# A change to a kernel

A Trainium2 kernel in raw Bass. Each change is traced through the code before it is run; then its result is given, and at the end why.

## The inputs

From the reference program:

~~~python
D_MODEL = 1024
BATCH = 1
SEQ = 512
DEPTH = 1
POOL_WIDTH = 512
POOL_WINDOWS = (2, 4, 8, 16)
POOL_GROUPS = 4
POOL_GROUP_DIM = POOL_WIDTH // POOL_GROUPS
SGU_WIDTH = 512
SGU_CHUNK = 128
SGU_HEADS = 4
SGU_HEAD_DIM = SGU_WIDTH // SGU_HEADS
SSM_WIDTH = 512
SSM_GROUP_DIM = 16
SSM_GROUPS = SSM_WIDTH // SSM_GROUP_DIM
SSM_STATE = 64
N_BRANCHES = 3
BRANCH_WIDTH = 512
IN_COLS = POOL_WIDTH + 2 * SGU_WIDTH + SSM_WIDTH + N_BRANCHES * D_MODEL
N_GROUPS = 4
EXPERTS_PER_GROUP = 8
N_EXPERTS = N_GROUPS * EXPERTS_PER_GROUP
EXPERT_TOP_K = 2
D_EXPERT = D_MODEL // 2
EPS = 1e-6
kernel_name = "hybrid_pool_sgu_s5_hmoe"
F32 = jnp.float32
~~~

The reference program's inputs, by name, type and shape:

~~~text
x: float32 [1, 512, 1024]
norm_mix_g: float32 [1, 1024]
w_in: float32 [1, 1024, 5120]
b_gate: float32 [1, 3072]
pool_w: float32 [1, 4, 128, 128]
pool_scale: float32 [1, 512]
sgu_ln_g: float32 [1, 512]
sgu_ln_b: float32 [1, 512]
sgu_w: float32 [1, 4, 128, 128]
sgu_b: float32 [1, 4, 128]
ssm_a_re: float32 [1, 32, 64]
ssm_a_im: float32 [1, 32, 64]
ssm_log_dt: float32 [1, 32]
ssm_b_re: float32 [1, 32, 64, 16]
ssm_b_im: float32 [1, 32, 64, 16]
ssm_c_re: float32 [1, 32, 16, 64]
ssm_c_im: float32 [1, 32, 16, 64]
ssm_d: float32 [1, 512]
glu_w: float32 [1, 512, 512]
glu_b: float32 [1, 512]
w_branch: float32 [1, 3, 512, 1024]
w_out: float32 [1, 1024, 1024]
norm_ffn_g: float32 [1, 1024]
router_group_w: float32 [1, 1024, 4]
router_group_b: float32 [1, 4]
router_expert_w: float32 [1, 1024, 32]
router_expert_b: float32 [1, 32]
exp_w_gate: float32 [1, 32, 1024, 512]
exp_w_up: float32 [1, 32, 1024, 512]
exp_w_down: float32 [1, 32, 512, 1024]
norm_final_g: float32 [1024]
~~~

## The kernel

This version passes the check below. Parts that the changes do not touch are left out, as marked.

~~~python
from contextlib import ExitStack
import math
import numpy as np
# ... lines 4 to 9 stand in the diff
ACT = mybir.ActivationFunctionType
X = mybir.AxisListType.X
P = 128
T = 512
NT = T // P
D = 1024
KD = D // P
W = 512
MW = W // P
EPS = 1e-6
G = 32
Q = G // 2
S = 64
CH = 16
J = 8
NC = T // J
# ... lines 26 to 29 left out
NOV = 2 * T // CAP - 2
NB = 2 * NE + NOV
# ... lines 32 to 54 stand in the diff
            g += [("rt", i - 1, 0), ("rt", i - 1, 1), ("lg", i - 1)]
    g += [("rt", NT - 1, 0), ("rt", NT - 1, 1), ("lg", NT - 1), "pos", "tok"]
    return {name: (i % 8, i // 8 + 1) for i, name in enumerate(g)}
class Steps:
    def __init__(self, eng, sem):
        self.eng, self.sem, self.n = eng, sem, 0
    def mark(self, ins):
        self.n += 1
        ins.then_inc(self.sem, 1)
    def wait(self):
        self.eng.wait_ge(self.sem, self.n)
    def then(self, ins):
        self.mark(ins)
        self.wait()
def trunk(nc, x, norm_mix_g, w_in, b_gate, pool_w, pool_scale, sgu_ln_g, sgu_ln_b, sgu_w, sgu_b,
# ... lines 70 to 78 left out
    with ExitStack() as ctx:
        ctx.enter_context(nc.allow_non_contiguous_dma(reason="small parameter vectors"))
        def sb(name, shape, dt=F32):
            return ctx.enter_context(nc.sbuf_tensor(name, shape, dt))
# ... lines 83 to 88 stand in the diff
        ab = sb("ab", [P, 2048])
        ub = sb("ub", [P, 2048])
# ... lines 91 to 101 stand in the diff
        pwrev = sb("pwrev", [P, 2, J, Q])
        icnt = sb("icnt", [P, 16])
        cols = sb("cols", [P, 64])
        stat = sb("stat", [P, 64])
        mean_var = sb("mean_var", [P, 2 * NT])
# ... lines 107 to 118 left out
        BG, GB, PSC, DSK, GMX, GFF, GFX = 0, 24, 28, 32, 36, 44, 52
        x3 = xb[:].rearrange("p (i d) -> p i d", i=NT)
        toep = xb[:].rearrange("p (g n) -> p g n", g=G)
        hT = hb[:].rearrange("p (k t) -> p k t", k=KD)
        A = ab[:].rearrange("p (m t) -> p m t", m=MW)
        U = ub[:].rearrange("p (m t) -> p m t", m=MW)
        C = cb[:].rearrange("p (m t) -> p m t", m=MW)
        V = vb[:].rearrange("p (m t) -> p m t", m=MW)
        M = mb[:].rearrange("p (k t) -> p k t", k=KD)
        slot_k = [ring[:, s].rearrange("p (k n) -> p k n", k=KD) for s in range(6)]
        slot_h = [ring[:, s].rearrange("p (k n) -> p k n", k=KF) for s in range(6)]
        spare = ring[:, 2:5].rearrange("p s n -> p (s n)")
        NCP = Q * (J + 1) * CH
        cp_re = spare[:, 0:NCP].rearrange("p (q j c) -> p q j c", q=Q, j=J + 1)
        cp_im = spare[:, NCP:2 * NCP].rearrange("p (q j c) -> p q j c", q=Q, j=J + 1)
# ... lines 134 to 141 left out
        u8v = u8.rearrange("p (g c) -> p g c", g=G)
        y8v = y8.rearrange("p (g c) -> p g c", g=G)
        yT = u8.rearrange("p (m t) -> p m t", m=MW)
        st_re = st[:, 0:Q * NC].rearrange("p (q c) -> p q c", q=Q)
        st_im = st[:, Q * NC:2 * Q * NC].rearrange("p (q c) -> p q c", q=Q)
# ... lines 147 to 153 left out
        gluw = mb[:, 2048:4096].rearrange("p (k n) -> p k n", k=MW)
# ... lines 155 to 161 left out
        wb_slot = [ring[:, 5, 2048 * i:2048 * (i + 1)].rearrange("p (k n) -> p k n", k=MW) for i in range(2)]
        rw = vb[:, 0:KD * 36].rearrange("p (k n) -> p k n", k=KD)
        sig = [vb[:, 512 + 512 * i:1024 + 512 * i] for i in range(2)]
# ... lines 165 to 174 left out
        eps = stat[:, 60:61]
# ... lines 176 to 199 left out
        x_in = [sem(f"x_in{i}") for i in range(NT)]
        params_in, consts_in, b_in = sem("params_in"), sem("consts_in"), sem("b_in")
        win_in = [sem(f"win_in{s}") for s in range(2)]
        wb_in = [sem(f"wb_in{s}") for s in range(2)]
        glu_in, router_in = sem("glu_in"), sem("router_in")
        x_again = sem("x_again")
        xc_stored, u8_in, y_stored, yT_in, ker_in = (sem(n) for n in ("xc_stored", "u8_in", "y_stored", "yT_in", "ker_in"))
# ... lines 207 to 219 stand in the diff
        onehot_ready, exp_in, exp_out, exp2_in, exp2_out = (sem(n) for n in ("onehot_ready", "exp_in", "exp_out", "exp2_in", "exp2_out"))
# ... lines 221 to 228 stand in the diff
        def per_side(name):
            return [sem(f"{name}{b}") for b in range(2)]
        ew_in = [{k: sem(f"{k}_weights_in{b}") for k in KINDS} for b in range(2)]
        done = [{k: sem(f"{k}_done{b}") for k in KINDS} for b in range(2)]
        xg_in, xt_full, xgT_ready, silu_ready = per_side("xg_in"), per_side("xt_full"), per_side("xgT_ready"), per_side("silu_ready")
        act_ready, at_full, actT_ready = per_side("act_ready"), per_side("at_full"), per_side("actT_ready")
# ... lines 235 to 243 stand in the diff
         ov_res_stored) = (sem("ov_" + n) for n in ("xg_in", "xt_full", "xgT_ready", "silu_ready", "act_ready",
                                                    "at_full", "actT_ready", "res_ready", "res_stored"))
        def full(eng, name):
            b, n = place[name]
            eng.wait_ge(bank_full[b], n)
            return ps[:, b]
        def taken(eng, name):
            b, n = place[name]
            eng.wait_ge(bank_out[b], n)
        def out_of(name):
            return bank_out[place[name][0]]
        block = ctx.enter_context(nc.Block())
        EW = ({"gate": 2, "up": 3, "down": 4}, {"gate": 5, "up": 0, "down": 1})
# ... lines 257 to 264 left out
        def weights(eng, b, kind, e, signal):
            src = w_src[kind][e] if isinstance(e, int) else w_src[kind][bass.ds(e, 1)]
            dst = ring[:, EW[b][kind]]
            if kind == "down":
                dst = slot_h[EW[b][kind]]
                if not isinstance(e, int):
                    src = src.rearrange("e p k n -> p (e k) n")
            elif not isinstance(e, int):
                src = src.rearrange("e p n -> (e p) n")
# ... lines 274 to 280 stand in the diff
            return t
        def hidden(b, kind, bank):
            w = slot_k[EW[b][kind]]
            for k in range(KD):
# ... lines 285 to 305 left out
        def second_of(eng, e):
            at = [second[0:1, c, e:e + 1] if isinstance(e, int) else second[0:1, c, bass.ds(e, 1)] for c in range(2)]
            return eng.value_load(at[0], min_val=0, max_val=1), eng.value_load(at[1], min_val=0, max_val=NE)
        def each_over(eng, body):
# ... lines 310 to 312 left out
            with eng.Fori(1, NOV) as o_:
                with eng.If(n > o_):
# ... lines 315 to 324 stand in the diff
                weights(sp, 1, kind, 1, ew_in[1][kind])
            for s in range(2):
                sp.wait_ge(h2_stored[s], 16 * 2)
            full(sp, ("rt", NT - 1, 1))
            sp.dma_start(hb[:, 0:D], norm_final_g.rearrange("(a d) -> a d", a=1).to_broadcast((P, D))).then_inc(gfin_in, 16)
            sp.wait_ge(ov_ready, 1)
# ... lines 331 to 337 stand in the diff
                    for kind in KINDS:
# ... lines 339 to 354 left out
        def experts_tensor(pe):
# ... lines 356 to 361 left out
            def turn(i, first):
                for b in range(2):
# ... lines 364 to 378 left out
                    with pe.If(flag > 0):
# ... lines 380 to 385 left out
                        turn_act(b).then_inc(at2_full, 1)
# ... lines 387 to 393 stand in the diff
            def over(o_, first):
# ... lines 395 to 468 left out
        def experts_scalar(act):
# ... lines 470 to 476 left out
            def turn(i, first):
                for b in range(2):
# ... lines 479 to 485 left out
                    with act.If(flag > 0):
                        act.wait_ge(done2["gate"], before + 1)
                        nc.scalar.activation(silu[b], ps[:, B_GATE, 0:HALF], ACT.Silu).then_inc(silu2_ready, 1)
# ... lines 489 to 495 stand in the diff
                turn(i, False)
# ... lines 497 to 508 left out
            for i in range(NT):
# ... lines 510 to 512 left out
                nc.scalar.activation(stat[:, 20 + i:21 + i], stat[:, 16 + i:17 + i], ACT.Sqrt, scale=1.0 / D,
                                     bias=eps).then_inc(std3_ready, 1)
        def gather_rows(dst, table_, idx, signal):
            nc.gpsimd.indirect_dma_start(dst, None, table_, bass.IndirectOffsetOnAxis(ap=idx, axis=0)).then_inc(signal, 16)
        def experts_gpsimd(gp):
            gp.wait_ge(idx_ready, 1)
            for s in range(2):
                gp.wait_ge(h2_stored[s], 16 * 2)
            def fetch(e, b, count, signal, copied, side):
# ... lines 522 to 535 stand in the diff
            with gp.Fori(1, TURNS) as i:
                for b in range(2):
                    fetch_second(i * 2 + (b - 2))
                    gp.wait_ge(xt_full[b], i)
# ... lines 540 to 545 left out
            def over(o_, first):
                if not first:
                    gp.wait_ge(ov_xt_full, o_)
                fetch(o_ + 2 * NE, 0, o_ + 1, ov_xg_in, ov_idx_copied, 2)
            n = each_over(gp, over)
            gp.wait_ge(results_stored, 1)
            for b in range(2):
# ... lines 553 to 559 stand in the diff
                for c in range(2):
# ... lines 561 to 563 left out
        def _(sp):
# ... lines 565 to 568 left out
            for r, c in enumerate((ssm_c_re, ssm_c_im)):
                for t in range(2):
                    sp.dma_start(c_nat[r][:, t].rearrange("p (two s) -> p two s", two=2),
                                 c[0].rearrange("(two t q) c s -> t (q c) two s", two=2, t=2)[t]).then_inc(params_in, 16)
            sp.dma_start(sgw_nat, sgu_w[0].rearrange("h t s -> t h s")).then_inc(params_in, 16)
            for i in range(NT):
                sp.dma_start(x3[:, i], x[0, i * P:(i + 1) * P, :]).then_inc(x_in[i], 16)
            def load_win(n, last=None):
                if last:
# ... lines 578 to 586 stand in the diff
            for r, b in enumerate((ssm_b_re, ssm_b_im)):
                for two in range(2):
                    sp.dma_start(b_raw[r][two * S:(two + 1) * S],
                                 b[0, two * Q:(two + 1) * Q].rearrange("q s c -> s q c")).then_inc(b_in, 16)
            load_win(0)
            load_win(1)
            sp.dma_start(cols[:, BG:BG + 24], b_gate[0].rearrange("(k p) -> p k", p=P)).then_inc(consts_in, 16)
# ... lines 594 to 605 stand in the diff
            sp.wait_ge(xc_stored, 16)
# ... lines 607 to 613 stand in the diff
            for r in range(0, n_rows, 4 * P):
                n = min(4 * P, n_rows - r)
                sp.dma_start(res_d[NE * CAP + r:NE * CAP + r + n, :].rearrange("(p r) d -> p (r d)", r=4),
                             xb[0:n // 4, :]).then_inc(over_zero, 16)
            sp.wait_ge(over_zero, 16 * ((n_rows + 4 * P - 1) // (4 * P)))
            for i in range(J):
# ... lines 620 to 645 stand in the diff
            def start(name):
                b, n = place[name]
                if n > 1:
                    pe.wait_ge(bank_out[b], n - 1)
                return ps[:, b]
            def end(name, ins):
                ins.then_inc(bank_full[place[name][0]], 1)
            def turn(name, ins_, ready=None):
                bank, at = start(name), 0
# ... lines 655 to 659 left out
            def product(name, pairs, cols_=512):
                bank = start(name)
                for i, (lhs, rhs) in enumerate(pairs):
                    t = nc.tensor.matmul(bank[0:lhs.shape[1], 0:cols_], lhs, rhs, start=i == 0, stop=i == len(pairs) - 1)
                end(name, t)
# ... lines 665 to 671 left out
            for i in range(NT):
                pe.wait_ge(xn_ready, i + 1)
                for h in range(2):
                    turn(("x", i, h), [x3[:, i, (4 * h + k) * P:(4 * h + k + 1) * P] for k in range(4)])
            taken(pe, ("x", NT - 1, 1))
            def channels(tag, n):
                pe.wait_ge(win_in[n % 2], 16 * (n // 2 + 1))
# ... lines 679 to 687 stand in the diff
                    turn(("bt", r, i), [bt_pre[r][:, q].rearrange("p j c -> p (j c)") for q in range(4 * i, 4 * i + 4)])
            pe.wait_ge(cp_ready, 1)
            for i in range(8):
                bank = start(("k", i))
                for g in range(4 * i, 4 * i + 4):
                    rows, q = slice(S * (g // Q), S * (g // Q + 1)), g % Q
                    o_ = bank[0:CH, P * (g % 4):P * (g % 4 + 1)]
# ... lines 695 to 701 stand in the diff
                for r in range(2):
                    bank = start(("bu", h, r))
                    for q in range(8 * h, 8 * h + 8):
                        for two in range(2):
# ... lines 706 to 712 stand in the diff
                product(("py", m), [(poolw[:, m], A[:, m])])
            pe.wait_ge(vn_ready, NT)
            pe.wait_ge(consts_made, 1)
            for h in range(4):
                bank = start(("sg", h))
                for n in range(NT):
# ... lines 719 to 754 stand in the diff
            def route(i):
# ... lines 756 to 769 left out
            bank = start("pos")
# ... lines 771 to 776 left out
            end("pos", t)
            pe.wait_ge(tok_in, 16)
            turn("tok", [tok_rows])
# ... lines 780 to 786 stand in the diff
            copy_out("ct", ub[:, 1024:1536])
            taken(act, "par")
# ... lines 789 to 795 left out
            nc.scalar.activation(stat[:, 4:8], stat[:, 0:4], ACT.Sqrt, scale=1.0 / D, bias=eps).then_inc(std_ready, 1)
            act.wait_ge(angle_ready, 1)
            nc.scalar.activation(c_("e1"), c_("r"), ACT.Exp).then_inc(act_prm, 1)
            nc.scalar.activation(c_("rho"), c_("r"), ACT.Exp, scale=float(J)).then_inc(act_prm, 1)
# ... lines 800 to 853 stand in the diff
                act.wait_ge(ssq2_ready, i + 1)
                nc.scalar.activation(stat[:, 12 + i:13 + i], stat[:, 8 + i:9 + i], ACT.Sqrt, scale=1.0 / D,
                                     bias=eps).then_inc(std2_ready, 1)
# ... lines 857 to 862 left out
        def _(v):
            vv = nc.vector
            step = Steps(v, dve_step)
            then, mark = step.then, step.mark
            def mul(o_, a, b):
                return vv.tensor_tensor(o_, a, b, ALU.mult)
            def add(o_, a, b):
                return vv.tensor_tensor(o_, a, b, ALU.add)
# ... lines 871 to 958 left out
            for n in range(3):
                dst = 1 if src != 1 else 2
# ... lines 961 to 966 left out
            while n < NC:
                k = (P, Q, n)
                cmul(tab_c[:, :, n:2 * n], tab_s[:, :, n:2 * n], (tab_c[:, :, 0:n], tab_s[:, :, 0:n]),
                     [z.unsqueeze(2).to_broadcast(k) for z in ph[src]], tt[:, :, 0:n])
                n *= 2
                if n < NC:
# ... lines 973 to 991 stand in the diff
                b_re = full(v, ("bu", h, 0)).rearrange("p (q c) -> p q c", q=8)
                b_im = full(v, ("bu", h, 1)).rearrange("p (q c) -> p q c", q=8)
                mark(mul(rot[0], b_re, tab_c[:, qs]))
                mark(mul(rot[1], b_im, tab_s[:, qs]))
                then(mul(rot[2], b_re, tab_s[:, qs]))
                vv.tensor_tensor(st_re[:, qs], rot[0], rot[1], ALU.add).then_inc(out_of(("bu", h, 0)), 1)
                taken(v, ("bu", h, 0))
                then(mul(rot[0], b_im, tab_c[:, qs]))
                vv.tensor_tensor(st_im[:, qs], rot[0], rot[2], ALU.subtract).then_inc(out_of(("bu", h, 1)), 1)
# ... lines 1001 to 1006 left out
            for h in range(2):
# ... lines 1008 to 1011 left out
                then(mul(r2, st_re[:, qs, c0], tab_s[:, qs, c0]))
                then(sub(st_re[:, qs, 1:NC], r0, r1))
                then(mul(r0, st_im[:, qs, c0], tab_c[:, qs, c0]))
# ... lines 1015 to 1055 stand in the diff
                    name = ("o", i, h)
                    dst = x3[:, i, W * h:W * (h + 1)]
                    vv.tensor_tensor(dst, dst, full(v, name), ALU.add).then_inc(out_of(name), 1)
# ... lines 1059 to 1127 left out
            then(vv.tensor_scalar(R["base"], R["base"], float(NE * CAP - CAP), None, ALU.add))
# ... lines 1129 to 1152 left out
        def _(gp):
# ... lines 1154 to 1177 left out
            for m in range(MW):
# ... lines 1179 to 1187 left out
                mark(g.tensor_tensor(w_[:, PAD:PAD + wide], w_[:, PAD:PAD + wide], icnt[:, 0:wide], ALU.mult))
# ... lines 1189 to 1195 stand in the diff
                            pattern=[[1, P]], channel_multiplier=-1).then_inc(masks_ready, 1)
            for i in range(NT):
                gp.wait_ge(h2_ready, i + 1)
                gp.dma_start(h2_d[i * P:(i + 1) * P, :], h2n[i % 2]).then_inc(h2_stored[i % 2], 16)
            gp.wait_ge(tok_zero, 16)
            gp.wait_ge(rows_ready, 1)
# ... lines 1202 to 1226 left out
~~~

## The check

Each version is built for the chip and then run in the instruction-level simulator with its race detector on. The run must end, and the outputs must be finite and agree with the reference within bounds. A version can fail by a data race, a semaphore race, a deadlock, NaN or inf, wrong values, a read of memory that it has not written, or a refusal by the build. The simulator fills memory that was never written with NaN and refuses most reads of bytes that still belong to an earlier tile.

## Change 1, to the kernel above

~~~diff
--- before.py
+++ after.py
@@ -4,6 +4,7 @@
 import concourse.bass as bass
 from concourse import mybir
 F32 = mybir.dt.float32
+F32R = mybir.dt.float32r
 I32 = mybir.dt.int32
 U32 = mybir.dt.uint32
 ALU = mybir.AluOpType
@@ -32,23 +33,21 @@
 BIG = 3.0e38
 MAGIC = 12582912.0
 C_SSM, C_V, C_POOL, C_U = 1536, 1024, 0, 512
-GATE_STEPS = [(half, k) for half in range(2) for k in range(3)]
-WIN_COLS = [C_SSM, C_V, C_POOL, C_U] + [2048 + k * D + half * W for half, k in GATE_STEPS]
+GATE_STEPS = [(half, k) for k in range(3) for half in range(2)]
+WIN_COLS = [C_SSM, C_POOL, C_U, C_V] + [2048 + k * D + half * W for half, k in GATE_STEPS]
 PRM = ["are", "aim", "ldt", "dt", "r", "th", "n", "n2", "t1", "t2", "t3", "thr", "nhalf", "s", "c", "cosm1",
        "cos", "sin", "e1", "rho", "tanh", "one_m", "inv", "em1", "nr", "ni", "m2", "wr", "wi",
        "cr1", "ci1", "cr2", "ci2", "ab"]
 def psum_groups():
     g = ["par", "ct", "wst"]
     g += [("x", i, h) for i in range(NT) for h in range(2)]
-    g += [("c", m) for m in range(MW)] + [("v", i) for i in range(NT)]
+    g += [("c", m) for m in range(MW)] + [("a", m) for m in range(MW)]
     g += [("bt", r, i) for r in range(2) for i in range(4)] + [("k", i) for i in range(8)]
-    g += [("a", m) for m in range(MW)] + [("bu", h, r) for h in range(2) for r in range(2)]
-    g += [("u", m) for m in range(MW)] + [("py", m) for m in range(MW)] + [("sg", h) for h in range(4)]
-    g += [("y", i) for i in range(4)]
+    g += [("bu", h, r) for h in range(2) for r in range(2)] + [("u", m) for m in range(MW)]
+    g += [("y", i) for i in range(4)] + [("v", i) for i in range(NT)] + [("gl", m) for m in range(MW)]
+    g += [("py", m) for m in range(MW)] + [("sg", h) for h in range(4)]
     for n in range(len(GATE_STEPS)):
         g += [f for m in range(MW) for f in (("gt", n, m), ("br", n, m))]
-        if n == 1:
-            g += [("gl", m) for m in range(MW)]
     for i in range(NT):
         g += [("o", i, 0), ("o", i, 1)]
         if i >= 1:
@@ -83,6 +82,7 @@
         def sem(name):
             return ctx.enter_context(nc.semaphore(name))
         ps = ctx.enter_context(nc.psum_tensor("ps", [P, 8, 512], F32))
+        base = (nc.sbuf_base + 31) // 32 * 32
         ring = sb("ring", [P, 6, 4096])
         xb = sb("xb", [P, 4096])
         hb = sb("hb", [P, 4096])
@@ -91,11 +91,22 @@
         cb = sb("cb", [P, 2048])
         vb = sb("vb", [P, 2048])
         mb = sb("mb", [P, 4096])
+        late = sb("late", [P, 2048])
+        lng = late[:, 0:W]
+        lnb = late[:, W:2 * W]
+        wst = late[:, 2 * W:3 * W].rearrange("p (h t) -> p h t", h=4)
+        poolw = late[:, 3 * W:4 * W].rearrange("p (g d) -> p g d", g=4)
         ident = sb("ident", [P, P])
-        lng = sb("lng", [P, W])
-        lnb = sb("lnb", [P, W])
-        wst = sb("wst", [P, 4, P])
-        poolw = sb("poolw", [P, 4, P])
+        def overlaid(name, shape, floats):
+            return nc.alloc_sbuf_tensor_at(name, shape, F32R, offset=base + 4 * floats)
+        O_X, O_H, O_A, O_U, O_C = (4096 * 6 + d for d in (0, 4096, 8192, 10240, 12288))
+        O_LATE = 4096 * 6 + 8192 + 4 * 2048 + 4096
+        h_hi, h_lo = overlaid("h_hi", [P, KD, T], O_X), overlaid("h_lo", [P, KD, T], O_H)
+        y_hi = overlaid("y_hi", [P, MW, T], O_LATE)
+        y_lo = [overlaid(f"y_lo{k}", [P, MW, T], at) for k, at in enumerate((O_A, O_U, O_C))]
+        SW = W // 2
+        wg_hi, wg_lo, wb_hi, wb_lo = ([overlaid(f"{n}{s}", [P, k, SW], 4096 * 2 + 6144 * s + at) for s in range(2)]
+                                      for n, k, at in (("wg_hi", KD, 0), ("wg_lo", KD, 2048), ("wb_hi", MW, 4096), ("wb_lo", MW, 5120)))
         prm = sb("prm", [P, len(PRM), Q])
         pw_re = sb("pw_re", [P, J + 1, Q])
         pw_im = sb("pw_im", [P, J + 1, Q])
@@ -207,13 +218,15 @@
         bank_full = [sem(f"bank_full{b}") for b in range(8)]
         bank_out = [sem(f"bank_out{b}") for b in range(8)]
         ident_ready, sgw_masked, ldt_spread, consts_made = (sem(n) for n in ("ident_ready", "sgw_masked", "ldt_spread", "consts_made"))
-        gp_step, dve_step, act_step = sem("gp_step"), sem("dve_step"), sem("act_step")
+        gp_step, dve_step = sem("gp_step"), sem("dve_step")
         ssq_ready, std_ready, xn_ready = sem("ssq_ready"), sem("std_ready"), sem("xn_ready")
         dt_ready, angle_ready, act_prm = sem("dt_ready"), sem("angle_ready"), sem("act_prm")
-        bbar_ready, cp_ready, btpre_ready = sem("bbar_ready"), sem("cp_ready"), sem("btpre_ready")
+        cp_ready, btpre_ready = sem("cp_ready"), sem("btpre_ready")
         var_ready, vstd_ready, vn_ready = sem("var_ready"), sem("vstd_ready"), sem("vn_ready")
-        toep_zero, diff_ready, st_ready, tables_ready = sem("toep_zero"), sem("diff_ready"), sem("st_ready"), sem("tables_ready")
-        ych_ready, yg_ready, glsig_ready, yc_ready = sem("ych_ready"), sem("yg_ready"), sem("glsig_ready"), sem("yc_ready")
+        toep_zero, diff_ready, st_ready = sem("toep_zero"), sem("diff_ready"), sem("st_ready")
+        ych_ready, yg_ready, yc_ready = sem("ych_ready"), sem("yg_ready"), sem("yc_ready")
+        h_hi_ready, h_lo_ready, w_hi_ready, w_lo_ready, y_hi_ready, y_lo_ready = (
+            sem(n) for n in ("h_hi_ready", "h_lo_ready", "w_hi_ready", "w_lo_ready", "y_hi_ready", "y_lo_ready"))
         merge_mul, merge_done, masks_ready = sem("merge_mul"), sem("merge_done"), sem("masks_ready")
         ssq2_ready, std2_ready, h2_ready = sem("ssq2_ready"), sem("std2_ready"), sem("h2_ready")
         h2_stored = [sem(f"h2_stored{i}") for i in range(2)]
@@ -221,8 +234,9 @@
         tok_zero, rows_ready, tok_scattered, tok_in = sem("tok_zero"), sem("rows_ready"), sem("tok_scattered"), sem("tok_in")
         out_stored, gfin_in, sums_ready, ssq3_ready, std3_ready, outrow_ready = (
             sem(n) for n in ("out_stored", "gfin_in", "sums_ready", "ssq3_ready", "std3_ready", "outrow_ready"))
-        over_zero, sp_passed = sem("over_zero"), sem("sp_passed")
-        fin_step, pe_passed, gp_passed = sem("fin_step"), sem("pe_passed"), sem("gp_passed")
+        over_zero = sem("over_zero")
+        fin_step = sem("fin_step")
+        passed = sem("passed")
         picked = [sem(f"picked{i}") for i in range(2)]
         idx_ready, ov_ready, idx_copied, ov_idx_copied = (sem(n) for n in ("idx_ready", "ov_ready", "idx_copied", "ov_idx_copied"))
         KINDS = ("gate", "up", "down")
@@ -235,9 +249,9 @@
         res_ready, res_stored = per_side("res_ready"), per_side("res_stored")
         done2 = {k: sem(f"second_{k}_done") for k in KINDS}
         (xg2_in, xt2_full, xgT2_ready, silu2_ready, act2_ready, at2_full, actT2_ready, res2_ready, res2_stored,
-         idx2_copied, act_passed, results_stored) = (
+         idx2_copied, results_stored) = (
             sem("second_" + n) for n in ("xg_in", "xt_full", "xgT_ready", "silu_ready", "act_ready", "at_full",
-                                         "actT_ready", "res_ready", "res_stored", "idx_copied", "act_passed",
+                                         "actT_ready", "res_ready", "res_stored", "idx_copied",
                                          "results_stored"))
         ov_w, ov_done = sem("ov_weights_in"), {k: sem(f"ov_{k}_done") for k in KINDS}
         (ov_xg_in, ov_xt_full, ov_xgT_ready, ov_silu_ready, ov_act_ready, ov_at_full, ov_actT_ready, ov_res_ready,
@@ -274,7 +288,7 @@
             eng.dma_start(dst, src).then_inc(signal, 16)
         xg2, res2 = vb[0:CAP, 0:D], cb[:, 1536:2048]
         def turn_x(pe, rows):
-            pe.sem_inc(pe_passed, 1)
+            pe.sem_inc(passed, 1)
             v = rows.rearrange("t (p k) -> t k p", k=KD)
             for k in range(KD):
                 t = nc.tensor.transpose(xt_bank[:, k], v[:, k], ident[0:CAP, 0:CAP])
@@ -315,10 +329,9 @@
                     body(o_, False)
             return n
         def experts_sync(sp):
-            sp.wait_ge(yc_ready, MW)
+            full(sp, ("br", 5, MW - 1))
             for kind in KINDS:
                 weights(sp, 0, kind, 0, ew_in[0][kind])
-            full(sp, ("br", 5, MW - 1))
             weights(sp, 1, "gate", 1, ew_in[1]["gate"])
             full(sp, ("o", NT - 1, 1))
             for kind in ("up", "down"):
@@ -331,7 +344,7 @@
             def second_through(b, e):
                 flag, before = second_of(sp, e)
                 sp.wait_ge(done2["down"], flag + before + 1)
-                sp.sem_inc(sp_passed, 1)
+                sp.sem_inc(passed, 1)
             with sp.Fori(1, TURNS) as i:
                 for b in range(2):
                     second_through(b, i * 2 + (b - 2))
@@ -387,7 +400,7 @@
                         pe.wait_ge(actT2_ready, before + 1)
                         down(b, B_RES2).then_inc(done2["down"], 1)
                         pe.wait_ge(res2_ready, before + 1)
-                        pe.sem_inc(pe_passed, 1)
+                        pe.sem_inc(passed, 1)
             turn(0, True)
             with pe.Fori(1, TURNS) as i:
                 turn(i, False)
@@ -489,7 +502,7 @@
                         results(res2, B_RES2, i * 2 + (b + NE), done2["down"], before + 2, res2_ready, before + 1,
                                 res2_stored, None)
                         act.wait_ge(res2_stored, before * 32 + 32)
-                        act.sem_inc(act_passed, 1)
+                        act.sem_inc(passed, 1)
             act.wait_ge(ov_ready, 1)
             turn(0, True)
             with act.Fori(1, TURNS) as i:
@@ -522,14 +535,14 @@
                 src = idx_u[:, e:e + 1] if isinstance(e, int) else idx_u[:, bass.ds(e, 1)]
                 nc.gpsimd.tensor_copy(idx_now[:, side:side + 1], src).then_inc(copied, 1)
                 gp.wait_ge(copied, count)
-                gp.sem_inc(gp_passed, 1)
+                gp.sem_inc(passed, 1)
                 gather_rows(xg[b] if b is not None else xg2, h2_d, idx_now[:, side:side + 1], signal)
             def fetch_second(e):
                 flag, before = second_of(gp, e)
                 with gp.If(flag > 0):
                     fetch(e + NE, None, before + 1, xg2_in, idx2_copied, 3)
                     gp.wait_ge(xt2_full, before + 1)
-                    gp.sem_inc(gp_passed, 1)
+                    gp.sem_inc(passed, 1)
             gp.wait_ge(ov_ready, 1)
             for b in range(2):
                 fetch(b, b, b + 1, xg_in[b], idx_copied, b)
@@ -553,7 +566,7 @@
                 gp.wait_ge(res_stored[b], TURNS * 32)
             with gp.If(n > 0):
                 gp.wait_ge(ov_res_stored, n * 32)
-                gp.sem_inc(gp_passed, 1)
+                gp.sem_inc(passed, 1)
             for i in range(NT):
                 if i >= 2:
                     gp.wait_ge(sums_ready, 2 * (i - 2) + 2)
@@ -578,9 +591,10 @@
                     full(sp, last)
                 src = (w_in[0][:, WIN_COLS[n]:WIN_COLS[n] + W] if n < 10 else w_out[0][:, (n - 10) * W:(n - 9) * W])
                 sp.dma_start(slot_k[n % 2], src.rearrange("(k p) n -> p k n", p=P)).then_inc(win_in[n % 2], 16)
-            def load_wb(n, last):
+            def load_wb(n, last=None):
                 half, k = GATE_STEPS[n]
-                full(sp, last)
+                if last:
+                    full(sp, last)
                 sp.dma_start(wb_slot[n % 2], w_branch[0, k][:, half * W:(half + 1) * W].rearrange(
                     "(k p) n -> p k n", p=P)).then_inc(wb_in[n % 2], 16)
             sp.dma_start(cols[:, GMX:GMX + KD], norm_mix_g[0].rearrange("(k p) -> p k", p=P)).then_inc(b_in, 16)
@@ -594,12 +608,12 @@
             for at, v, k in ((GB, glu_b, 4), (PSC, pool_scale, 4), (DSK, ssm_d, 4), (GFF, norm_ffn_g, KD)):
                 sp.dma_start(cols[:, at:at + k], v[0].rearrange("(k p) -> p k", p=P)).then_inc(consts_in, 16)
             sp.dma_start(cols[:, GFX:GFX + KD], norm_ffn_g[0].rearrange("(p k) -> p k", p=P)).then_inc(consts_in, 16)
-            sp.dma_start(poolw[:], pool_w[0].rearrange("g c d -> c g d")).then_inc(consts_in, 16)
+            sp.dma_start(poolw, pool_w[0].rearrange("g c d -> c g d")).then_inc(consts_in, 16)
             sp.dma_start(bs_row[:], sgu_b[0:1]).then_inc(consts_in, 16)
             sp.dma_start(rbias[:, 0:4], router_group_b[0:1]).then_inc(consts_in, 16)
             sp.dma_start(rbias[:, 4:36], router_expert_b[0:1]).then_inc(consts_in, 16)
-            sp.dma_start(lng[:], sgu_ln_g[0:1].to_broadcast((P, W))).then_inc(consts_in, 16)
-            sp.dma_start(lnb[:], sgu_ln_b[0:1].to_broadcast((P, W))).then_inc(consts_in, 16)
+            sp.dma_start(lng, sgu_ln_g[0:1].to_broadcast((P, W))).then_inc(consts_in, 16)
+            sp.dma_start(lnb, sgu_ln_b[0:1].to_broadcast((P, W))).then_inc(consts_in, 16)
             taken(sp, ("c", MW - 1))
             sp.dma_start(xc_d.rearrange("(m p) t -> p m t", p=P), C).then_inc(xc_stored, 16)
             load_win(2, ("c", MW - 1))
@@ -607,7 +621,7 @@
             for j in range(J):
                 sp.dma_start(u8v[CH * j:CH * (j + 1)],
                              xc_d.rearrange("(g c) (j n) -> j c g n", c=CH, j=J)[j]).then_inc(u8_in, 16)
-            load_win(3, ("v", NT - 1))
+            load_win(3, ("a", MW - 1))
             taken(sp, ("k", 7))
             sp.wait_ge(toep_zero, 1)
             n_rows = (NB - NE) * CAP
@@ -620,26 +634,26 @@
                 sp.dma_start(toep[CH * i:CH * (i + 1), :, CH * i:P], ker[:, :, 0:P - CH * i]).then_inc(ker_in, 16)
             sp.wait_ge(ker_in, 16 * J)
             sp.dma_start(gluw, glu_w[0].rearrange("(k p) n -> p k n", p=P)).then_inc(glu_in, 16)
-            load_win(4, ("a", MW - 1))
             load_wb(0, ("bu", 1, 1))
             load_wb(1, ("bu", 1, 1))
-            load_win(5, ("u", MW - 1))
-            full(sp, ("sg", 3))
-            sp.dma_start(rw[:, :, 0:4], router_group_w[0].rearrange("(k p) n -> p k n", p=P)).then_inc(router_in, 16)
-            sp.dma_start(rw[:, :, 4:36], router_expert_w[0].rearrange("(k p) n -> p k n", p=P)).then_inc(router_in, 16)
-            full(sp, ("y", 3))
-            sp.dma_start(x3, x[0].rearrange("(i p) d -> p i d", p=P)).then_inc(x_again, 16)
+            load_win(4, ("u", MW - 1))
             taken(sp, ("y", 3))
             for j in range(J):
                 sp.dma_start(y_d.rearrange("(g c) (j n) -> j c g n", c=CH, j=J)[j],
                              y8v[CH * j:CH * (j + 1)]).then_inc(y_stored, 16)
             sp.wait_ge(y_stored, 16 * J)
             sp.dma_start(yT, y_d.rearrange("(m p) t -> p m t", p=P)).then_inc(yT_in, 16)
-            for n in range(2, 6):
-                load_win(4 + n, ("gt", n - 2, MW - 1))
-                load_wb(n, ("br", n - 2, MW - 1))
-            load_win(10, ("gt", 4, MW - 1))
-            load_win(11, ("gt", 5, MW - 1))
+            load_win(5, ("v", NT - 1))
+            full(sp, ("sg", 3))
+            sp.dma_start(rw[:, :, 0:4], router_group_w[0].rearrange("(k p) n -> p k n", p=P)).then_inc(router_in, 16)
+            sp.dma_start(rw[:, :, 4:36], router_expert_w[0].rearrange("(k p) n -> p k n", p=P)).then_inc(router_in, 16)
+            for n in range(2, 8):
+                sp.wait_ge(w_lo_ready, 2 * (n - 1))
+                load_win(4 + n)
+                if n < 6:
+                    load_wb(n)
+            full(sp, ("gt", 5, MW - 1))
+            sp.dma_start(x3, x[0].rearrange("(i p) d -> p i d", p=P)).then_inc(x_again, 16)
             experts_sync(sp)
         @block.tensor
         def _(pe):
@@ -679,9 +693,7 @@
                 for m in range(MW):
                     product((*tag, m), [(slot_k[n % 2][:, k, m * P:(m + 1) * P], hT[:, k]) for k in range(KD)])
             channels(("c",), 0)
-            pe.wait_ge(win_in[1], 16)
-            for i in range(NT):
-                product(("v", i), [(hT[:, k, i * P:(i + 1) * P], slot_k[1][:, k]) for k in range(KD)])
+            channels(("a",), 1)
             pe.wait_ge(btpre_ready, 1)
             for r in range(2):
                 for i in range(4):
@@ -695,7 +707,6 @@
                     nc.tensor.matmul(o_, b_bar[0][rows, q], cp_re[rows, q, 0:J].rearrange("p j c -> p (j c)"), start=True, stop=False)
                     t = nc.tensor.matmul(o_, b_bar[1][rows, q], cp_im[rows, q, 0:J].rearrange("p j c -> p (j c)"), start=False, stop=True)
                 end(("k", i), t)
-            channels(("a",), 2)
             pe.wait_ge(u8_in, 16 * J)
             taken(pe, ("bt", 1, 3))
             for h in range(2):
@@ -706,7 +717,25 @@
                             t = nc.tensor.matmul(bank[S * two:S * (two + 1), NC * (q % 8):NC * (q % 8 + 1)],
                                                  btT[r][:, q, S * two:S * (two + 1)], u8v[:, two * Q + q], start=True, stop=True)
                     end(("bu", h, r), t)
-            channels(("u",), 3)
+            channels(("u",), 2)
+            pe.wait_ge(ker_in, 16 * J)
+            pe.wait_ge(st_ready, 1)
+            for i in range(4):
+                bank = start(("y", i))
+                for g in range(8 * i, 8 * i + 8):
+                    rows, q = slice(S * (g // Q), S * (g // Q + 1)), g % Q
+                    o_ = bank[:, NC * (g % 8):NC * (g % 8 + 1)]
+                    nc.tensor.matmul(o_, toep[:, g], u8v[:, g], start=True, stop=False)
+                    nc.tensor.matmul(o_, cp_re[rows, q, 1:J + 1].rearrange("p j c -> p (j c)"), st_re[rows, q], start=False, stop=False)
+                    t = nc.tensor.matmul(o_, cp_im[rows, q, 1:J + 1].rearrange("p j c -> p (j c)"), st_im[rows, q], start=False, stop=True)
+                end(("y", i), t)
+            pe.wait_ge(win_in[1], 16 * 2)
+            for i in range(NT):
+                product(("v", i), [(hT[:, k, i * P:(i + 1) * P], slot_k[1][:, k]) for k in range(KD)])
+            pe.wait_ge(glu_in, 16)
+            pe.wait_ge(yg_ready, MW)
+            for m in range(MW):
+                product(("gl", m), [(gluw[:, k, m * P:(m + 1) * P], C[:, k]) for k in range(MW)])
             pe.wait_ge(consts_in, 16 * 12)
             for m in range(MW):
                 pe.wait_ge(diff_ready, m + 1)
@@ -719,36 +748,18 @@
                     nc.tensor.matmul(bank[:, n * P:(n + 1) * P], ones_row[:], bs_row[0:1, h], start=True, stop=False)
                     t = nc.tensor.matmul(bank[:, n * P:(n + 1) * P], V[:, n, h * P:(h + 1) * P], wst[:, h], start=False, stop=True)
                 end(("sg", h), t)
-            pe.wait_ge(ker_in, 16 * J)
-            pe.wait_ge(st_ready, 1)
-            for i in range(4):
-                bank = start(("y", i))
-                for g in range(8 * i, 8 * i + 8):
-                    rows, q = slice(S * (g // Q), S * (g // Q + 1)), g % Q
-                    o_ = bank[:, NC * (g % 8):NC * (g % 8 + 1)]
-                    nc.tensor.matmul(o_, toep[:, g], u8v[:, g], start=True, stop=False)
-                    nc.tensor.matmul(o_, cp_re[rows, q, 1:J + 1].rearrange("p j c -> p (j c)"), st_re[rows, q], start=False, stop=False)
-                    t = nc.tensor.matmul(o_, cp_im[rows, q, 1:J + 1].rearrange("p j c -> p (j c)"), st_im[rows, q], start=False, stop=True)
-                end(("y", i), t)
+            def split(w_hi, w_lo, x_hi, x_lo, n, cs):
+                return [(w[:, k, cs], x_[:, k]) for k in range(n) for w, x_ in ((w_hi, x_hi), (w_hi, x_lo), (w_lo, x_hi))]
+            pe.wait_ge(h_lo_ready, 1)
             for n, (half, k_) in enumerate(GATE_STEPS):
-                pe.wait_ge(win_in[n % 2], 16 * ((4 + n) // 2 + 1))
-                pe.wait_ge(wb_in[n % 2], 16 * (n // 2 + 1))
-                if n == 0:
-                    taken(pe, ("py", MW - 1))
-                elif n == 1:
-                    taken(pe, ("sg", 3))
-                elif n == 2:
-                    pe.wait_ge(yc_ready, MW)
-                Y = (A, U, C)[k_]
                 for m in range(MW):
-                    ms = slice(m * P, (m + 1) * P)
-                    product(("gt", n, m), [(slot_k[n % 2][:, k, ms], hT[:, k]) for k in range(KD)])
-                    product(("br", n, m), [(wb_slot[n % 2][:, k, ms], Y[:, k]) for k in range(MW)])
-                if n == 1:
-                    pe.wait_ge(glu_in, 16)
-                    pe.wait_ge(yg_ready, MW)
-                    for m in range(MW):
-                        product(("gl", m), [(gluw[:, k, m * P:(m + 1) * P], C[:, k]) for k in range(MW)])
+                    s, cs = m // 2, slice(P * (m % 2), P * (m % 2 + 1))
+                    if m % 2 == 0:
+                        pe.wait_ge(w_lo_ready, 2 * n + s + 1)
+                    product(("gt", n, m), split(wg_hi[s], wg_lo[s], h_hi, h_lo, KD, cs))
+                    if m == 0 and half == 0:
+                        pe.wait_ge(y_lo_ready, k_ + 1)
+                    product(("br", n, m), split(wb_hi[s], wb_lo[s], y_hi, y_lo[k_], MW, cs))
             taken(pe, ("br", 5, MW - 1))
             for s in range(2):
                 pe.wait_ge(win_in[s], 16 * 6)
@@ -780,7 +791,6 @@
             experts_tensor(pe)
         @block.scalar
         def _(act):
-            step = Steps(act, act_step)
             def copy_out(name, dst, rows=P, cols_=512):
                 nc.scalar.copy(dst, full(act, name)[0:rows, 0:cols_]).then_inc(out_of(name), 1)
             copy_out("par", prm[:, 0:3].rearrange("p n q -> p (n q)"), cols_=48)
@@ -800,54 +810,71 @@
             nc.scalar.activation(c_("tanh"), c_("r"), ACT.Tanh, scale=0.5).then_inc(act_prm, 1)
             nc.scalar.activation(c_("s"), c_("nhalf"), ACT.Sin).then_inc(act_prm, 1)
             nc.scalar.activation(c_("c"), c_("ab"), ACT.Sin).then_inc(act_prm, 1)
-            copy_out("wst", wst[:].rearrange("p h t -> p (h t)"))
+            copy_out("wst", wst.rearrange("p h t -> p (h t)"))
             for m in range(MW):
                 name = ("c", m)
                 nc.scalar.copy(C[:, m].rearrange("p (j c) -> p c j", j=J),
                                full(act, name).rearrange("p (c j) -> p c j", j=J)).then_inc(out_of(name), 1)
-            for i in range(NT):
-                name = ("v", i)
-                nc.scalar.activation(V[:, i], full(act, name), ACT.Gelu_apprx_tanh).then_inc(out_of(name), 1)
-            act.wait_ge(var_ready, 1)
-            nc.scalar.activation(stat[:, 40:44], stat[:, 32:36], ACT.Sqrt, bias=eps).then_inc(vstd_ready, 1)
+            for m in range(MW):
+                copy_out(("a", m), A[:, m])
             for r in range(2):
                 for i in range(4):
                     copy_out(("bt", r, i), btT[r][:, 4 * i:4 * i + 4].rearrange("p q n -> p (q n)"))
             for i in range(8):
                 copy_out(("k", i), ker[:, 4 * i:4 * i + 4].rearrange("p g n -> p (g n)"), rows=CH)
             for m in range(MW):
-                copy_out(("a", m), A[:, m])
-            for m in range(MW):
                 name = ("u", m)
                 nc.scalar.activation(U[:, m], full(act, name), ACT.Gelu_apprx_tanh).then_inc(out_of(name), 1)
+            act.wait_ge(st_ready, 1)
+            for i in range(4):
+                copy_out(("y", i), y8v[:, 8 * i:8 * i + 8].rearrange("p g c -> p (g c)"))
+            for i in range(NT):
+                name = ("v", i)
+                nc.scalar.activation(V[:, i], full(act, name), ACT.Gelu_apprx_tanh).then_inc(out_of(name), 1)
+            for m in range(MW):
+                act.wait_ge(ych_ready, m + 1)
+                nc.scalar.activation(C[:, m].rearrange("p (c j) -> p c j", j=J),
+                                     yT[:, m].rearrange("p (j c) -> p c j", j=J), ACT.Gelu_apprx_tanh).then_inc(yg_ready, 1)
+            act.wait_ge(var_ready, 1)
+            nc.scalar.activation(stat[:, 40:44], stat[:, 32:36], ACT.Sqrt, bias=eps).then_inc(vstd_ready, 1)
+            full(act, ("y", 3))
+            nc.scalar.copy(h_hi[:], hT).then_inc(h_hi_ready, 1)
+            act.wait_ge(yg_ready, MW)
             act.wait_ge(consts_in, 16 * 12)
+            for m in range(MW):
+                name = ("gl", m)
+                nc.scalar.activation(yT[:, m], full(act, name), ACT.Sigmoid, bias=cols[:, GB + m:GB + m + 1]).then_inc(out_of(name), 1)
+            def upper(n, s):
+                act.wait_ge(win_in[n % 2], 16 * ((4 + n) // 2 + 1))
+                act.wait_ge(wb_in[n % 2], 16 * (n // 2 + 1))
+                if n >= 1:
+                    full(act, ("br", n - 1, 2 * s + 1))
+                nc.scalar.copy(wg_hi[s][:], slot_k[n % 2][:, :, SW * s:SW * (s + 1)]).then_inc(w_hi_ready, 1)
+                nc.scalar.copy(wb_hi[s][:], wb_slot[n % 2][:, :, SW * s:SW * (s + 1)]).then_inc(w_hi_ready, 1)
+            act.wait_ge(yc_ready, MW)
+            upper(0, 0)
+            upper(0, 1)
             for m in range(MW):
                 name = ("py", m)
                 nc.scalar.activation(A[:, m], full(act, name), ACT.Copy, scale=cols[:, PSC + m:PSC + m + 1]).then_inc(out_of(name), 1)
-            act.wait_ge(st_ready, 1)
-            for i in range(4):
-                copy_out(("y", i), y8v[:, 8 * i:8 * i + 8].rearrange("p g c -> p (g c)"))
+            taken(act, ("py", MW - 1))
+            full(act, ("sg", 3))
             for n, (half, k_) in enumerate(GATE_STEPS):
+                if half == 0:
+                    if k_ == 1:
+                        taken(act, ("sg", 3))
+                    if k_ >= 1:
+                        full(act, ("br", n - 1, MW - 1))
+                    nc.scalar.copy(y_hi[:], (A, U, C)[k_]).then_inc(y_hi_ready, 1)
                 for m in range(MW):
                     i = n * MW + m
                     col = BG + k_ * KD + half * MW + m
                     if i >= 2:
                         act.wait_ge(merge_done, i - 1)
                     name = ("gt", n, m)
-                    bank = full(act, name)
-                    nc.scalar.activation(sig[i % 2], bank, ACT.Sigmoid, bias=cols[:, col:col + 1]).then_inc(out_of(name), 1)
-                if n == 0:
-                    for m in range(MW):
-                        act.wait_ge(ych_ready, m + 1)
-                        nc.scalar.activation(C[:, m].rearrange("p (c j) -> p c j", j=J),
-                                             yT[:, m].rearrange("p (j c) -> p c j", j=J), ACT.Gelu_apprx_tanh).then_inc(yg_ready, 1)
-                if n == 1:
-                    for m in range(MW):
-                        name = ("gl", m)
-                        bank = full(act, name)
-                        if m == 0:
-                            act.wait_ge(yg_ready, MW)
-                        nc.scalar.activation(yT[:, m], bank, ACT.Sigmoid, bias=cols[:, GB + m:GB + m + 1]).then_inc(out_of(name), 1)
+                    nc.scalar.activation(sig[i % 2], full(act, name), ACT.Sigmoid, bias=cols[:, col:col + 1]).then_inc(out_of(name), 1)
+                    if m % 2 == 1 and n < 5:
+                        upper(n + 1, m // 2)
             for i in range(NT):
                 taken(act, ("o", i, 1))
                 nc.scalar.activation(cb[:, 0:1024], x3[:, i], ACT.Square, accum_out=stat[:, 8 + i:9 + i]).then_inc(ssq2_ready, 1)
@@ -973,19 +1000,6 @@
                     dst = 1 if src != 1 else 2
                     cmul(*ph[dst], ph[src], ph[src], c_("t1"))
                     src = dst
-            for i in range(NT):
-                taken(v, ("v", i))
-                then(vv.bn_stats(stat[:, 44:50], V[:, i]))
-                mark(vv.bn_aggr(mean_var[:, 2 * i:2 * i + 2], stat[:, 44:50]))
-                step.wait()
-            v.wait_ge(consts_in, 16 * 12)
-            vv.tensor_copy(stat[:, 32:36], mean_var[:].rearrange("p (i two) -> p two i", two=2)[:, 1]).then_inc(var_ready, 1)
-            v.wait_ge(vstd_ready, 1)
-            then(vv.reciprocal(stat[:, 36:40], stat[:, 40:44]))
-            for i in range(NT):
-                then(vv.tensor_scalar(V[:, i], V[:, i], mean_var[:, 2 * i:2 * i + 1], stat[:, 36 + i:37 + i], ALU.subtract, ALU.mult))
-                then(mul(V[:, i], V[:, i], lng[:]))
-                add(V[:, i], V[:, i], lnb[:]).then_inc(vn_ready, 1)
             v.wait_ge(diff_ready, MW)
             for h in range(2):
                 qs = slice(8 * h, 8 * h + 8)
@@ -1015,41 +1029,61 @@
                 then(add(st_im[:, qs, 1:NC], r2, r0))
             then(vv.memset(st_re[:, :, 0:1], 0.0))
             vv.memset(st_im[:, :, 0:1], 0.0).then_inc(st_ready, 1)
+            v.wait_ge(consts_in, 16 * 12)
+            v.wait_ge(yT_in, 16)
+            for m in range(MW):
+                vv.scalar_tensor_tensor(yT[:, m], C[:, m], cols[:, DSK + m:DSK + m + 1], yT[:, m], ALU.mult, ALU.add).then_inc(ych_ready, 1)
+            for i in range(NT):
+                taken(v, ("v", i))
+                then(vv.bn_stats(stat[:, 44:50], V[:, i]))
+                mark(vv.bn_aggr(mean_var[:, 2 * i:2 * i + 2], stat[:, 44:50]))
+                step.wait()
+            v.wait_ge(consts_in, 16 * 12)
+            vv.tensor_copy(stat[:, 32:36], mean_var[:].rearrange("p (i two) -> p two i", two=2)[:, 1]).then_inc(var_ready, 1)
+            v.wait_ge(vstd_ready, 1)
+            then(vv.reciprocal(stat[:, 36:40], stat[:, 40:44]))
+            for i in range(NT):
+                then(vv.tensor_scalar(V[:, i], V[:, i], mean_var[:, 2 * i:2 * i + 1], stat[:, 36 + i:37 + i], ALU.subtract, ALU.mult))
+                then(mul(V[:, i], V[:, i], lng))
+                add(V[:, i], V[:, i], lnb).then_inc(vn_ready, 1)
+            for m in range(MW):
+                taken(v, ("gl", m))
+            for m in range(MW):
+                vv.tensor_tensor(C[:, m], C[:, m], yT[:, m], ALU.mult).then_inc(yc_ready, 1)
+            v.wait_ge(h_hi_ready, 1)
+            full(v, ("v", NT - 1))
+            vv.tensor_tensor(h_lo[:], hT, h_hi[:], ALU.subtract).then_inc(h_lo_ready, 1)
+            def lower(n, s):
+                v.wait_ge(w_hi_ready, 2 * (2 * n + s) + 2)
+                mark(vv.tensor_tensor(wg_lo[s][:], slot_k[n % 2][:, :, SW * s:SW * (s + 1)], wg_hi[s][:], ALU.subtract))
+                vv.tensor_tensor(wb_lo[s][:], wb_slot[n % 2][:, :, SW * s:SW * (s + 1)], wb_hi[s][:], ALU.subtract).then_inc(w_lo_ready, 1)
+            lower(0, 0)
+            lower(0, 1)
             taken(v, ("u", MW - 1))
             for h in range(4):
                 name = ("sg", h)
                 vv.tensor_tensor(U[:, h], U[:, h], full(v, name), ALU.mult).then_inc(out_of(name), 1)
-            def merge(n):
-                half, k_ = GATE_STEPS[n]
+            muls = 0
+            for n, (half, k_) in enumerate(GATE_STEPS):
+                if half == 0:
+                    v.wait_ge(y_hi_ready, k_ + 1)
+                    vv.tensor_tensor(y_lo[k_][:], (A, U, C)[k_], y_hi[:], ALU.subtract).then_inc(y_lo_ready, 1)
                 for m in range(MW):
                     i = n * MW + m
                     name = ("br", n, m)
                     taken(v, ("gt", n, m))
                     bank, dst = full(v, name), M[:, half * MW + m]
                     if k_ == 0:
-                        ins = vv.tensor_tensor(dst, sig[i % 2], bank, ALU.mult)
-                        ins.then_inc(out_of(name), 1)
-                        taken(v, name)
+                        vv.tensor_tensor(dst, sig[i % 2], bank, ALU.mult).then_inc(out_of(name), 1)
                     else:
                         vv.tensor_tensor(prod, sig[i % 2], bank, ALU.mult).then_inc(merge_mul, 1)
-                        muls[0] += 1
-                        v.wait_ge(merge_mul, muls[0])
+                        muls += 1
+                        v.wait_ge(merge_mul, muls)
                         vv.tensor_tensor(dst, dst, prod, ALU.add).then_inc(out_of(name), 1)
-                        taken(v, name)
+                    taken(v, name)
                     vv.tensor_copy(stat[:, 61:62], stat[:, 28:29]).then_inc(merge_done, 1)
-            muls = [0]
-            v.wait_ge(ker_in, 16 * J)
-            merge(0)
-            v.wait_ge(yT_in, 16)
-            for m in range(MW):
-                vv.scalar_tensor_tensor(yT[:, m], C[:, m], cols[:, DSK + m:DSK + m + 1], yT[:, m], ALU.mult, ALU.add).then_inc(ych_ready, 1)
-            merge(1)
-            for m in range(MW):
-                taken(v, ("gl", m))
-            for m in range(MW):
-                vv.tensor_tensor(C[:, m], C[:, m], yT[:, m], ALU.mult).then_inc(yc_ready, 1)
-            for n in range(2, 6):
-                merge(n)
+                    if m % 2 == 1 and n < 5:
+                        lower(n + 1, m // 2)
             v.wait_ge(x_again, 16)
             def residual(i):
                 for h in range(2):
@@ -1189,7 +1223,7 @@
                 then(g.tensor_scalar(w_[:, PAD + wide:], w_[:, PAD + wide:], 1.0 / wide, None, ALU.mult))
                 g.tensor_tensor(src, w_[:, PAD:], src, ALU.subtract).then_inc(diff_ready, 1)
                 gp.wait_ge(diff_ready, m + 1)
-            gp.wait_ge(vn_ready, NT)
+            full(gp, ("br", 5, MW - 1))
             mark(g.memset(lnb[:, 0:P], 1.0))
             then(g.memset(lng[:, 0:P], 1.0))
             g.affine_select(out=lng[:, 0:P], in_=lng[:, 0:P], compare_op=ALU.is_gt, fill=0.0, base=0,
~~~

### Trace

1. The diff in order.
   - A dtype `F32R` is added.
   - `GATE_STEPS` becomes k-major. `WIN_COLS` becomes SSM, POOL, U, V. `psum_groups` is reordered.
   - `late` (2048 floats) takes in `lng`, `lnb`, `wst`, `poolw`. F32R tensors are overlaid on `xb`, `hb`, `ab`, `ub`, `cb`, `late` and ring slots 2 to 4.
   - Semaphores: `h_hi_ready`, `h_lo_ready`, `w_hi_ready`, `w_lo_ready`, `y_hi_ready`, `y_lo_ready` are added, and one `passed` replaces four.
   - Sync: expert weights wait for `("br", 5, 3)`, loads are reordered, and `x_again` moves late.
   - Tensor: a, bt, k, bu, u, y, v, gl, py, sg, then split products.
   - Scalar: evacuations are reordered, with `upper` and `y_hi`. Vector: `lower`, `h_lo`, `y_lo`, and the merge inline. GpSimd: the mask memsets wait for the last br.

2. Overlay addresses, in floats from `base`: ring 0, xb 24576, hb 28672, ab 32768, ub 34816, cb 36864, vb 38912, mb 40960, late 45056. `O_X` = 24576, `O_H` = 28672, `O_A` = 32768, `O_U` = 34816, `O_C` = 36864. `O_LATE` = 24576+8192+8192+4096 = 45056. All agree. The weight parts start at 8192+6144*s with 2048+2048+1024+1024 = 6144 floats, so they end at 20480, the start of slot 5, and `wb_slot` is not touched. `late` equals the four 512-float tensors it replaces, so SBUF does not grow. How the builder treats `alloc_sbuf_tensor_at` is not printed.

3. Does the PSUM order match the tensor queue? Indices: par, ct, wst 0-2; x 3-10; c 11-14; a 15-18; bt 19-26; k 27-34; bu 35-38; u 39-42; y 43-46; v 47-50; gl 51-54; py 55-58; sg 59-62; gates 63-110. The printed tensor code issues exactly this order. v0 (47, bank 7) needs u0 (39) out, gl0 (51, bank 3) needs y0 (43), sg0 (59) needs gl0 (51), and gt(0,0) (63, bank 7) needs py0 (55). Each takeout is by an engine that reaches it earlier, as step 4 checks.

4. Is there a cycle before the gate loop?
   - Scalar: u, `st_ready`, y, v, `ych_ready`, `var_ready`, gl, `yc_ready`, upper(0,*), py.
   - Vector: bu, `st_ready`, `yT_in`, ych, v statistics, `vstd_ready`, vn, gl taken, yc, h_lo, lower(0,*), sg.
   - `yT_in` needs `taken(sp, ("y", 3))`, which Scalar gives before it waits on ych. v is taken before var. Tensor's gl needs `yg_ready` 4, which follows ych. py needs `diff_ready`, and sg needs vn, which does not depend on gl.
   - upper(0,*) needs load 4 (after u3), load 5 is after v3, and wb 0 and 1 come after bu. No cycle.

5. Window loads: `channels(("a",), 1)` waits `win_in[1]` >= 16, `channels(("u",), 2)` waits `win_in[0]` >= 32, and v waits `win_in[1]` >= 32. The contents are POOL, U and V, as `WIN_COLS` now says. Load 3 overwrites slot 1 only after `("a", 3)` is full.

6. Can h_hi or h_lo destroy live data? h_hi lands on `toep`; Scalar has `full(act, ("y", 3))`, after the last toep matmul. h_lo overwrites hT; Vector waits `h_hi_ready` (Scalar's read) and `full(v, ("v", NT - 1))`, the last Tensor read of hT. Tensor waits `h_lo_ready` before reading either. x returns to xb after `full(sp, ("gt", 5, MW - 1))`, the last use of h_hi. Closed.

7. Ring 2 to 4 under upper(0,*): cp, and probably st, u8 and y8, lie there. `yc_ready` 4 follows `yT_in`, `y_stored`, the y products and the gl multiplication, so these are finished whichever of them share the space.

8. Weight handshake. upper(n,s) gives two increments, and lower waits 2*(2n+s)+2: 2 and 4 for n=0, 6 for (1,0), 24 for (5,1). `w_lo_ready` becomes 2n+s+1, the value Tensor waits for. The increment sits on the wb_lo write only. wg_lo precedes it on the same queue; the Trainium skill's TensorE page calls Vector strict FIFO, and the drain ends each operation before the next unheld one. Reuse: upper(n+1,s) waits `full(act, ("br", n, 2 * s + 1))`, after the last read of side s. Closed.

9. Reload of slots: for n=2, `w_lo_ready` >= 2 is lower(0,1). For n=4 it is 6, lower(2,1). For n=7 it is 12, lower(5,1). Each follows both readers of slot n%2. Totals: 6 loads per slot, so 96 = `16 * 6`. At step n=4 upper(5,0) needs load 9, which waits only for 8, already reached in step 2. No cycle.

10. y halves. y_hi (k=0) overwrites lng, lnb, wst, poolw. `full(act, ("sg", 3))` covers wst and, through `vn_ready`, lng and lnb; py covers poolw. `taken(act, ("py", MW - 1))` covers A on the in-order Scalar. At n=2, `taken(act, ("sg", 3))` covers U and `full` of br(1,3) covers the old y_hi; at n=4, br(3,3) and the earlier `yc_ready` cover C. Vector writes y_lo[k] in place after `y_hi_ready`, and Tensor waits `y_lo_ready` k+1 before br. The half-1 steps reuse both halves unchanged.

11. Does the merge lose a guard? The removed `v.wait_ge(ker_in, 16 * J)` protected mb. Tensor now waits `ker_in` before y, and gluw's readers finish before yc; the first write to M follows br(0,0). sig in vb follows sg3 full, the last V read. `merge_done` i-1 still guards sig[i%2]; k=0 covers both halves of M before the k=1 adds.

12. GpSimd's mask memsets in `late` follow br(5,3), the last y_hi read. `passed` is incremented by several queues, but no printed wait uses it. Semaphores go down by 8 and up by 7.

13. A is now written before bt and k rather than after them, and GpSimd's pooling can start earlier. Could `bt_pre`, `b_bar`, or the pooling scratch share that space with live data? Those declarations and GpSimd's first lines are left out. `btT` appears to be tied to slot 5 by the bu waits, but `bt_pre` is not placed by any printed line. This stays unresolved and carries no finding.

14. Legality and values: F32R operands are written by Scalar copy or Vector subtract into F32R tensors, outputs are 512 fp32 columns in one bank, and hi*hi + hi*lo + lo*hi drops only lo*lo. Each group has one start and one stop over 24 or 12 matmuls. The in-place subtracts use identical patterns, so no shifted overlap arises.

15. Weighing: no printed line yields a fault. The riskiest new access is the in-place h_lo write over hT, closed by `full(v, ("v", NT - 1))` with `h_hi_ready`. The residual risk is an unseen overlay meeting the earlier A writes, which would show as a race. The forecast is a pass.

Verdict before the run: it passes the check (chance of passing: 70 in 100).

### Result

The version passed the check.

## Why change 1 passed

A near version failed with a data race:

~~~text
RaceCondition: Single-core race (core 0)
WRITE(cb) without proper synchronization with prior op READ(cb) which is PE instruction #440, but this WRITE is only synchronized with PE instructions through #431.
Prior Instruction I-895 :  PE Matmult wait:S[bank_out6]>=6 out=[dt.float32@ps_set+3072:[[4096, 128], [1, 512]]] in=[dt.float32@cb_set:[[2048, 128], [1, 512]], dt.float32@mb_set+2432:[[4096, 128], [1, 128]]] start_tensor_calc=True stop_tensor_calc=False tile_size=(128, 128) tile_position=(0, 0) 
[cut]
~~~

From that version to this one:

~~~diff
--- before.py
+++ after.py
@@ -1049,4 +1049,5 @@
             for m in range(MW):
                 taken(v, ("gl", m))
+            for m in range(MW):
                 vv.tensor_tensor(C[:, m], C[:, m], yT[:, m], ALU.mult).then_inc(yc_ready, 1)
             v.wait_ge(h_hi_ready, 1)
~~~

The easiest break is the in-place gate on C. `product(("gl", m), [(gluw[:, k, m * P:(m + 1) * P], C[:, k]) for k in range(MW)])` makes every gl group read all four blocks of C, while Vector runs `vv.tensor_tensor(C[:, m], C[:, m], yT[:, m], ALU.mult)`. The new version keeps two loops. The first waits `taken(v, ("gl", m))` for all four groups, so gl3 has ended and been evacuated before C[:, 0] changes.

The near version had one loop, so C[:, 0] was written after only gl0 was taken. Its message fits. PE #440 starts at PSUM float 3072, which is bank 6, and waits `bank_out6>=6`. Group gl3 has index 54, hence bank 6 and count 7. Its weights at `mb_set+2432` are 2048 + 384: gluw k=0, m=3. Its moving operand is the first 512 columns of `cb`. With four matmuls per group, gl0 ends at #431, exactly where the message says synchronization stops. The Vector write is likely C[:, 0]; the message does not print that instruction.

The rule, from the message and the code: an overwrite of what another engine reads needs a wait that covers every earlier reader on that engine, not only the group with the same index.

The trace in hindsight. The forecast was right. Steps 4 and 11 touch the deciding place ("gl taken, yc"; "gluw's readers finish before yc"), but neither says that each gl group reads all of C, and step 15 names h_lo as the riskiest access. Step 8 is false in "the drain ends each operation before the next unheld one": the Trainium skill's VectorE page says that a next operation which is not held starts earlier. The pass shows only that the checker accepts the single `w_lo_ready` increment. Step 11 on `ker_in` protecting mb, step 7 on what lies in slots 2 to 4, and step 13 rested on left-out lines. The result settles step 13's doubt for the checker: no overlay race was reported. Whether the chip behaves so is not run.

To carry over. When an in-place update overwrites an operand that every group of a product reads in full, check that what is waited for before the first write covers all groups, not only the group with the matching index.
